# A change to a kernel

A Trainium2 kernel in raw Bass. Each change is traced through the code before it is run; then its result is given, and at the end why.

## The inputs

From the reference program:

~~~python
D_MODEL = 1024
BATCH = 1
SEQ = 256
DEPTH = 2
HEAD_DIM = 64
N_HEADS = D_MODEL // HEAD_DIM
SB_HEADS = N_HEADS // 2
NSA_HEADS = N_HEADS - SB_HEADS
NSA_KV_GROUPS = 2
FOX_HEADS = N_HEADS
CMP_LEN = 32
CMP_STRIDE = 16
SEL_LEN = 64
SEL_TOP = 16
WINDOW = 512
N_BRANCH = 3
Q_BLOCK = 128
ROPE_THETA = 500000.0
ROT_DIM = HEAD_DIM // 4
D_FF = 256 * ((8 * D_MODEL // 3 + 255) // 256)
CONV_WIDTH = 3
NORM_EPS = 1e-6
N_EVEN = (DEPTH + 1) // 2
N_ODD = DEPTH // 2
SB_W = SB_HEADS * HEAD_DIM
NSA_QW = NSA_HEADS * HEAD_DIM
NSA_KVW = NSA_KV_GROUPS * HEAD_DIM
EVEN_SPLITS = (SB_W, SB_W, SB_W, NSA_QW) + (NSA_KVW,) * 6 + (NSA_HEADS * N_BRANCH,)
EVEN_IN = sum(EVEN_SPLITS)
FOX_W = FOX_HEADS * HEAD_DIM
ODD_SPLITS = (FOX_W, FOX_W, FOX_W, FOX_HEADS)
ODD_IN = sum(ODD_SPLITS)
N_A_LAYERS = DEPTH // 2
N_B_LAYERS = DEPTH - N_A_LAYERS
D_FF_2 = 2816
A_HEADS = 8
A_KEY_DIM = 128
A_VAL_DIM = D_MODEL // A_HEADS
A_FORGET_DIM = A_HEADS * A_KEY_DIM
A_CHUNK = 64
B_GROUPS = 3
def setup_inputs(seed=0):
    out = dict(first_inputs(seed))
    for name, value in second_inputs(seed + 1).items():
        if name != "x":
            out[name + "_2"] = value
    return out
def setup_inputs(seed=0):
    import zlib
    import numpy as np
    out = dict(_drawn_inputs(seed))
    spreads = {}
    factors = {'ev_cmp_pos_k': 8.0, 'ffn_conv_b': 3.286, 'k_gain_2': 4.075, 'b_q_gain_2': 3.897}
    for name, (base, spread) in spreads.items():
        noise = np.random.default_rng([zlib.crc32(name.encode()), seed]).standard_normal(out[name].shape)
        drawn = base * np.exp(spread * noise) if base else spread * noise
        out[name] = jnp.asarray(drawn.astype(out[name].dtype))
    for name, factor in factors.items():
        out[name] = (out[name] * factor).astype(out[name].dtype)
    return out
~~~

## The kernel

This version passes the check below. Parts that the changes do not touch are left out, as marked.

~~~python
import math
from contextlib import ExitStack
import numpy as np
import concourse.bass as bass
from concourse import mybir
P = 128
T = 256
D = 1024
KT = D // P
DFF = 2816
CW = 256
NJ = DFF // CW
# ... lines 13 to 15 left out
DH = 64
N_CMP = 15
# ... lines 18 to 20 left out
U32 = mybir.dt.uint32
# ... lines 22 to 27 left out
GAIN_ROW = {"even": 0, "fox": 8, "conv0": 16, "conv1": 24, "final": 32, "kv": 40, "glu0": 48, "hgrn": 56,
            "glu1": 64, "glu2": 72, "dilated": 80, "glu3": 88}
ROW_OUT_GAIN, ROW_LB, ROW_KG, ROW_QG, VEC_ROWS = 96, 97, 113, 116, 119
CONV_ROWS = 4 * (DFF // P)
def constants():
    c = {}
    idx = np.arange(P)
# ... lines 35 to 52 left out
    c["causal"] = np.concatenate([np.zeros((P, P), np.float32), tri, tri], 1)
    st = (idx[:, None] < idx[None, :])
    one = np.ones((P, P), bool)
    keep = np.concatenate([st, one, st], 1)
    c["sb_negkeep"] = np.where(keep, -1.0, 0.0).astype(np.float32)
    c["sb_bias"] = np.where(keep, 0.0, NEG).astype(np.float32)
    c["suffix"] = (idx[:, None] >= idx[None, :]).astype(np.float32)
    tpos = (np.arange(2)[None, :, None] * P + idx[:, None, None])
# ... lines 61 to 71 stand in the diff
    sel[32 + np.arange(16), np.arange(16)] = -1.0
    c["selneg"] = sel
    c["dup16"] = (idx[None, :] == idx[:16, None] + 32 * (idx[None, :] >= 32)).astype(np.float32)
    u = np.arange(384)
    dist = 255 - u
    hot = np.zeros((32, 3, 384), np.float32)
    msk = np.zeros((16, 3, 384), np.float32)
# ... lines 79 to 101 left out
def build(nc, A, out, plan=PLAN):
    ctx = ExitStack()
    with ctx:
# ... lines 105 to 107 left out
        def sem(name):
            return ctx.enter_context(nc.semaphore(name))
# ... lines 110 to 113 left out
        xh = sb("xh", [P, KT, T], F32R)
        xl = sb("xl", [P, KT, T], F32R)
# ... lines 116 to 119 left out
        std_c, rs_c = sb("std_c", [P, 2]), sb("rs_c", [P, 2])
        vecs = sb("vecs", [P, VEC_ROWS])
        gain2 = sb("gain2", [P, KT])
        convv = sb("convv", [P, 2, CONV_ROWS])
        eps_c, one_c = sb("eps_c", [P, 1]), sb("one_c", [P, 1])
# ... lines 125 to 127 left out
        bank = [ctx.enter_context(nc.psum_tensor(f"bank{i}", [P, 512], F32)) for i in range(8)]
        arena_at = nc.sbuf_base
        arena = sb("arena", [P, ARENA])
        dk_r = nc.alloc_sbuf_tensor_at("dk_r", [P, 16, T], F32R, offset=arena_at)
        top = [0]
        def take(*shape, at=None):
            n = int(np.prod(shape))
            o = top[0] if at is None else at
            top[0] = o + n
            assert top[0] <= ARENA, top[0]
            v = arena[:, o:o + n]
            if len(shape) == 2:
                return v.rearrange("p (a b) -> p a b", a=shape[0])
            if len(shape) == 3:
                return v.rearrange("p (a b c) -> p a b c", a=shape[0], b=shape[1])
            return v
        layout = constants()[1]
        def block_consts(b):
            n = sum(w for _, w in layout[b].values())
            buf = take(n)
            return buf, {k: buf[:, o:o + w] for k, (o, w) in layout[b].items()}, sem(b + "_const_in")
        top[0] = 0
        DK, DV = take(24, T), take(2, 3 * D)
        F0 = top[0]
        vec_in = take(3, P)
        top[0] = ARENA - (8 + 6 + 1 + 1) * T
        sq, ssum, ssq, std_b = take(8, T), take(6, T), take(T), take(T)
        top[0] = F0
# ... lines 156 to 162 left out
        lo_ok = {"V": sem("lo_ok_v"), "P": sem("lo_ok_p")}
# ... lines 164 to 188 left out
        def cols(w, c0, n=CW):
            return ("cols", w, c0, n)
        W = {
            w: A[w] for w in ("ev_in", "ev_out", "od_in", "od_out", "hg_in", "hg_out", "kv", "dq", "do")
        }
        ffn_in, ffn_out = {}, {}
        for i, b in enumerate(("conv0", "conv1", "glu0", "glu1", "glu2", "glu3")):
            ffn_in[b], ffn_out[b] = A["ffn_in"][i], A["ffn_out"][i]
        streams = {
            "even": [cols("ev_in", CW * c) for c in (0, 2, 4, 8, 9, 10, 6, 7)] + [cols("ev_in", 2816, 24)]
            + [cols("ev_in", CW * c) for c in (1, 3, 5)]
# ... lines 200 to 206 stand in the diff
            + [cols("do", CW * c) for c in range(4)],
        }
        info = {}
        n_chunk = n_y = n_x = n_ff = n_st = n_xg = n_sq = 0
        def prep(block, y, after=None):
            nonlocal n_x, n_st, n_xg, n_sq
            r = {"y": y, "x0": n_x, "xg0": n_xg, "sq0": n_sq, "st": n_st, "kind": y if isinstance(y, str) else "add",
# ... lines 214 to 282 left out
        def hi_until(act, n):
            while done_hi[0] <= min(n, total_chunks - 1):
                split_hi(act, done_hi[0])
                done_hi[0] += 1
        def lo_until(dve, n):
            while done_lo[0] <= min(n, total_chunks - 1):
                if lo_by[done_lo[0]] == "V":
                    split_lo(dve, nc.vector, done_lo[0])
                done_lo[0] += 1
        def alpha(b):
            return 0.5 if b.startswith("glu") else 1.0
        before = {plan[i + 1] if i + 1 < len(plan) else "end": plan[i] for i in range(len(plan))}
# ... lines 295 to 302 left out
        class Soft:
            def __init__(self, units, ns, late, att, pt, nm, rr, copies, held=(), woven=False):
# ... lines 305 to 316 left out
                gates = sum(un.get("gate") is not None for un in units)
# ... lines 318 to 448 left out
                    rec_step(nc.vector.tensor_tensor(both[:, :, 2:4], both[:, :, 2:4], un["gate"], ALU.mult))
# ... lines 450 to 551 left out
        def pe_half(pe, n, B, mode, h, width=CW, first=None, tiles=None, acts=None, freed=False, ks=range(KT)):
# ... lines 553 to 574 left out
        def pe_chunk(pe, n, B, mode, width=CW, first=None, tiles=None, freed=False):
            for h in range(1 if mode == "fm" and width <= P else 2):
                pe_half(pe, n, B, mode, h, width, first, tiles, freed=freed)
        def pe_part_of(pe, n, B, h, ks, tiles, acts, order=tuple(range(KT))):
            if h == 0 and order[0] in ks:
                wait_split(pe, n)
                nc.tensor.matmul(B[:, :], zero16[:, :], zero16[:, :].unsqueeze(1).broadcast_to([1, 4, P]), start=True,
                                 stop=False, skip_group_check=True)
            wh, wl = slot(n, CW, hi), slot(n, CW, lo)
            e = slice(h * P, (h + 1) * P)
            for k in ks:
                tiles(k)
                last = product(B[:, h * T:(h + 1) * T], wh[:, k, e], wl[:, k, e], acts[0][:, k, :], acts[1][:, k, :],
                               False, k == order[-1], skip_group_check=True)
            if h == 1 and order[-1] in ks:
                last.then_inc(chunk_mul, 1)
        def pe_residual(pe, b, n0, tiles):
            for i in range(4):
                pe_chunk(pe, n0 + i, bank[4 + i], "fm", tiles=tiles if i == 0 else None, freed=i == 3)
        def first_xg(b):
            return info[b]["prep"]["xg0"]
        def ff_in(pe, j, par, n, F, first, it=None):
            if first is None:
                pe.wait_ge(ff_read, 2 * (F + j))
            for h in range(2):
                wait_split(pe, n + h, it)
                wh, wl = slot(n + h, of=hi), slot(n + h, of=lo)
                B = bank[2 * par + h]
# ... lines 603 to 645 left out
        def dve_ff_step(dve, b, j, par, F, first, conv, it=None):
# ... lines 647 to 698 left out
        def act_ff_step(act, b, j, par, F, first, conv, it=None):
# ... lines 700 to 709 left out
            else:
                layer, G = conv
                act.wait_ge(ff_conv, 3 * (G + j) + 3)
                for e in range(2):
                    last = nc.scalar.activation(ff_s[:, par, e, :], ff_c[:, par, e, :], ACT.Silu,
                                                bias=convv[:, layer, bass.ds(2 * j + (3 * (DFF // P) + e), 1)])
# ... lines 716 to 722 left out
        def ff_loop(eng, step, b, done, rescale=None):
# ... lines 724 to 741 left out
        def dve_prep(dve, b, scale):
# ... lines 743 to 750 left out
            for i in range(4):
                xs = x[:, 2 * i:2 * i + 2, :]
                if r["kind"] == "add":
                    kind, val = r["y"][i]
# ... lines 755 to 783 left out
            if b == FINAL:
# ... lines 785 to 787 left out
                nc.vector.tensor_tensor(fin_s[:, 4:6, :], fin_s[:, 0:2, :], fin_s[:, 2:4, :], ALU.add).then_inc(fin_dve, 1)
                dve.wait_ge(fin_dve, 2)
                nc.vector.tensor_tensor(fin_q, fin_s[:, 4, :], fin_s[:, 5, :], ALU.add).then_inc(fin_dve, 1)
            lo_until(dve, info[b]["c0"] + 3)
        def dve_rs(dve, b):
            st = info[b]["st"]
            dve.wait_ge(std_new, st)
            if b == FINAL:
                nc.vector.reciprocal(fin_rc, std_c[:, :])
                nc.vector.reciprocal(fin_rb, std_b[:, :]).then_inc(fin_dve, 1)
# ... lines 798 to 806 left out
                nc.vector.reciprocal(std_b[:, :], fin_vb).then_inc(fin_dve, 1)
                dve.wait_ge(fin_dve, 7)
                nc.vector.tensor_tensor(rs_c[:, :], std_c[:, :], fin_rc, ALU.mult)
                nc.vector.tensor_tensor(rs_b[:, :], std_b[:, :], fin_rb, ALU.mult).then_inc(rs_new, 1)
                dve.wait_ge(rs_new, st)
                return
            nc.vector.reciprocal(rs_c[:, :], std_c[:, :])
# ... lines 814 to 827 stand in the diff
            if r["kind"] == "regain" or outputs_in_xh(r):
                r["free0"] = n_free
                n_free += 3
        def act_prep(act, b):
            r = info[b]["prep"]
            if r["kind"] == "add" and r["y"][0][0] == "c":
                hi_until(act, r["y"][2][1] + 2 if b != "end" else total_chunks - 1)
# ... lines 835 to 838 left out
            by_tiles = r["kind"] == "regain" or outputs_in_xh(r)
            if info[b]["c0"] > 0 and not by_tiles:
                act.wait_ge(chunk_mul, info[b]["c0"] - 2)
            if b == plan[0]:
                hi_until(act, 0)
            for i in range(4):
                if r["kind"] != "regain":
                    act.wait_ge(x_new, r["x0"] + i + 1)
                if by_tiles:
                    act.wait_ge(*((xh_free, r["free0"] + i + 1) if i < 3 else (chunk_mul, info[b]["c0"])))
# ... lines 849 to 857 left out
            if b == FINAL:
                for t in range(KT):
                    nc.scalar.activation(fin_x2[:, t, :], x[:, t, :], ACT.Square,
                                         scale=vecs[:, GAIN_ROW["final"] + t:GAIN_ROW["final"] + t + 1]).then_inc(fin_act, 1)
# ... lines 862 to 869 left out
        def make_even():
            top[0] = 0
            top[0] = 16 * T
            out_h, out_l = dk_r[:, 0:8, :], dk_r[:, 8:16, :]
            SQ, SK, NQ = take(4, T), take(4, T), take(4, T)
# ... lines 875 to 877 left out
            KCV = take(2, T)
# ... lines 879 to 882 left out
            GT = take(2, 24)
# ... lines 884 to 902 left out
            consts, C, const_in = block_consts("even")
# ... lines 904 to 906 left out
            LK, AZ = take(4, 384), take(4, 384)
            pj_fm, pj_tm = sem("ev_fm"), sem("ev_tm")
# ... lines 909 to 923 left out
            gates = GT[:, :, :].rearrange("p t (e h b) -> p h e t b", e=2, b=3)
# ... lines 925 to 943 left out
            def sb_suffix(pe, grp):
                for i in range(4):
                    pe.wait_ge(lk_ok, 4 * grp + i + 1)
                    B, L = sb_bank(grp, i), LK[:, i, :]
# ... lines 948 to 1005 left out
            def halves(B):
                return B[:, :].rearrange("p (e t) -> p e t", e=2)
# ... lines 1008 to 1134 left out
            def out_part(pe, c, ks):
                for h in range(2):
                    if h == 0 and 0 in ks and c >= 2:
                        pe.wait_ge(*soft.at("o", c + 1))
                    pe_part_of(pe, n0 + 12 + c, bank[(3, 5, 6)[c]], h, ks, lambda k: pe.wait_ge(*of_tile(k)), (out_h, out_l),
                               tile_order)
# ... lines 1141 to 1332 left out
        def make_fox():
            top[0] = 0
            Q, KF, V = take(8, T), take(8, T), take(2, D)
# ... lines 1336 to 1378 left out
            def of_chunk(c):
                g, m = group_of(c)
                return (pj_tm, g + 1) if m == 2 else (pj_fm, 2 + 2 * g + m)
# ... lines 1382 to 1399 left out
            def out_part(c, h, ks):
                def run(pe):
                    if h == 0 and 0 in ks:
                        pe.wait_ge(*(of_chunk(12) if c == 0 else soft.at("masked", 16)))
                    pe_part_of(pe, n0 + 13 + c, bank[(3, 0, 1, 2)[c]], h, ks, lambda k: pe.wait_ge(*soft.at("o", k + 1)),
                               (out_h, out_l))
                return run
# ... lines 1407 to 1422 left out
            def pe_part(pe):
# ... lines 1424 to 1438 left out
            def dve_part(dve):
# ... lines 1440 to 1456 left out
                nc.vector.tensor_tensor(cum_r[32:48, :], bank[4][32:48, 0:T], cum_r[32:48, :].bitcast(F32),
                                        ALU.subtract).then_inc(cum_ok, 1)
                dve.wait_ge(const_in, 16)
                soft_dve(dve, soft)
            def act_part(act):
# ... lines 1462 to 1465 left out
                nc.scalar.activation(AB[0:16, :], AB[0:16, :], ACT.Exp, scale=-1.0).then_inc(f_abs, 1)
                act.wait_ge(f_abs, 2)
                nc.scalar.activation(AB[0:16, :], AB[0:16, :], ACT.Ln, bias=one_c[0:16, :]).then_inc(f_abs, 1)
                act.wait_ge(small_in, 16 * 3)
                nc.scalar.activation(sel_r[:, :], SEL_IN[:, :], ACT.Copy).then_inc(sel_ok, 1)
                act.wait_ge(rs_new, info["fox"]["st"])
# ... lines 1472 to 1474 left out
                nc.scalar.activation(cum_r[:, :], bank[4][:, 0:T], ACT.Copy).then_inc(cum_hi, 1)
                soft_act(act, soft)
            def act_ahead(act):
                act.dma_start(consts, A["consts_fox"]).then_inc(const_in, 16)
                act.dma_start(SEL_IN[:, :], A["selneg"]).then_inc(small_in, 16)
                act.dma_start(BF[0:16, :], A["b_f"]).then_inc(small_in, 16)
                act.dma_start(D16[0:16, :], A["dup16"]).then_inc(small_in, 16)
            assert top[0] <= F0
# ... lines 1483 to 1655 stand in the diff
                for c in range(4):
                    hi_until(act, n0 + c + 3)
                    act.wait_ge(pj_fm, c + 1)
# ... lines 1659 to 1716 stand in the diff
            s = {k: sem(f"{tag}_{k}") for k in ("lin", "sqr", "mean", "log", "rec", "done")}
            n0, st = info[tag]["c0"], info[tag]["st"]
            consts, C, const_in = block_c
            def mean(pe, c):
                if c == 0:
                    pe.wait_ge(const_in, 16)
                pe.wait_ge(s["sqr"], c + 1)
# ... lines 1724 to 1727 left out
            def pe_part(pe):
# ... lines 1729 to 1736 left out
            def dve_norm(dve, k):
                for k in (k, k + 1):
                    dve.wait_ge(s["rec"], k + 1)
                    d2 = dst[:, 2 * k:2 * k + 2, :]
                    nc.vector.scalar_tensor_tensor(d2, d2, gain(k // 4), tmp_r[k % 2], ALU.mult,
                                                   ALU.mult).then_inc(s["done"], 1)
            def dve_part(dve):
                rs2 = rs_b[:, :].unsqueeze(1).broadcast_to([P, 2, T])
                for c in range(12):
                    lo_until(dve, n0 + c + 2)
                    dve.wait_ge(chunk_mul, n0 + c + 1)
                    B = bank[c % 4][:, :].rearrange("p (e t) -> p e t", e=2)
# ... lines 1749 to 1764 left out
            def act_part(act):
# ... lines 1766 to 1777 left out
        def make_kv():
# ... lines 1779 to 1781 left out
            consts, C, const_in = block_consts("kv")
            n0 = info["kv"]["c0"]
            lin, sqr, mean_ok, log_ok, rec_ok, done = (sem("kv_" + k) for k in ("lin", "sqr", "mean", "log", "rec", "done"))
            small_in, rel_mm, rel_ok, v_ok = sem("kv_small_in"), sem("kv_rel_mm"), sem("kv_rel_ok"), sem("kv_v")
            def pe_part(pe):
# ... lines 1787 to 1821 left out
            def dve_part(dve):
                rs2 = rs_b[:, :].unsqueeze(1).broadcast_to([P, 2, T])
# ... lines 1824 to 1924 left out
            def take_out(dve, c, lows=True):
                if lows:
                    lo_until(dve, n0 + c + 2)
                dve.wait_ge(chunk_mul, n0 + c + 1)
                if c >= 6:
                    dve.wait_ge(*soft.at("qk", 3 * (2 * (c // 3) - 2)))
                d2, B, r2 = (turned_round(queries(c)),
                             *(v.rearrange("p e (a b) -> p e a b", a=2) for v in (
                                 bank_of(c)[:, :].rearrange("p (e t) -> p e t", e=2),
                                 rs_b[:, :].unsqueeze(1).broadcast_to([P, 2, T]))))
                nc.vector.tensor_tensor(d2, B, r2, ALU.mult).then_inc(lin, 1)
# ... lines 1936 to 1985 left out
            def out_part(c, h, ks):
                def run(pe):
                    if 0 < c and h == 0 and 0 in ks:
                        pe.wait_ge(*soft.at("masked", 48))
                    if c == 0 and h == 0 and 0 in ks:
                        pe.wait_ge(log_ok, 12)
                    pe_part_of(pe, n0 + 12 + c, bank[(3, 0, 1, 2)[c]], h, ks, lambda k: pe.wait_ge(*soft.at("o", k + 1)),
                               (out_h, out_l))
                return run
# ... lines 1995 to 2190 left out
ARENA = 25396
# ... lines 2192 to 2198 left out
    at = np.arange(2840)
# ... lines 2200 to 2204 left out
    whole = {"ev_in": ev_in, "ev_out": ev_out, "od_in": g["od_w_in"][0],
             "od_out": g["od_w_out"][0], "hg_in": g["a_w_in_2"][0], "hg_out": g["a_w_out_2"][0],
             "kv": g["w_kv_2"], "dq": g["b_w_q_2"][0], "do": g["b_w_o_2"][0]}
# ... lines 2208 to 2244 left out
~~~

## The check

Each version is built for the chip and then run in the instruction-level simulator with its race detector on. The run must end, and the outputs must be finite and agree with the reference within bounds. A version can fail by a data race, a semaphore race, a deadlock, NaN or inf, wrong values, a read of memory that it has not written, or a refusal by the build. The simulator fills memory that was never written with NaN and refuses most reads of bytes that still belong to an earlier tile.

## Change 1, to the kernel above

~~~diff
--- before.py
+++ after.py
@@ -61,11 +61,9 @@
     ok = (np.arange(N_CMP) * 16 + 31)[None, None, :] <= tpos
     c["cmp_bias"] = np.where(ok, 0.0, NEG).astype(np.float32).reshape(P, 2 * N_CMP)
     c["cmp_keep"] = ok.astype(np.float32).reshape(P, 2 * N_CMP)
-    lv = [np.eye(P, dtype=bool)]
-    for b in (64, 32, 16, 8, 4, 2, 1):
-        s, t = idx[:, None] // b, idx[None, :] // b
-        lv.append((s % 2 == 0) & (t == s + 1))
-    c["level"] = np.stack(lv, 1).astype(np.float32).reshape(P, 8 * P)
+    own, col = idx[:, None] % DH, np.arange(DH)[None, :]
+    lv = [own == col] + [(own // b % 2 == 0) & (col // b == own // b + 1) for b in (1, 2, 4, 8, 16, 32)]
+    c["level"] = np.stack(lv, 1).astype(np.float32).reshape(P, 7 * DH)
     c["block64"] = ((idx[:, None] // DH == idx[None, :] // DH) / np.float32(DH)).astype(np.float32)
     sel = np.zeros((P, 16), np.float32)
     sel[np.arange(16), np.arange(16)] = -1.0
@@ -200,7 +198,7 @@
             + [cols("ev_out", CW * c) for c in range(4)],
             "fox": [cols("od_in", 3072, 16)] + [cols("od_in", D * m + CW * g) for g in range(4) for m in range(3)]
             + [cols("od_out", CW * c) for c in range(4)],
-            "hgrn": [cols("hg_in", c0 + CW * c) for c0 in (D, 0, 3 * D, 2 * D) for c in range(4)]
+            "hgrn": [cols("hg_in", c0 + CW * c) for c0 in (D, 0, 2 * D, 3 * D) for c in range(4)]
             + [cols("hg_out", CW * c) for c in range(4)],
             "kv": [cols("kv", CW * (c // 2 + 12 * (c % 2))) for c in range(24)],
             "dilated": [cols("dq", CW * (4 * g + hg)) for hg in range(4) for g in range(3)]
@@ -814,14 +812,14 @@
             nc.vector.reciprocal(rs_b[:, :], std_b[:, :]).then_inc(rs_new, 1)
             dve.wait_ge(rs_new, st)
         def y_bank_of(b, i):
-            return bank[{"even": (3, 5, 6, 7), "fox": (3, 0, 1, 2),
+            return bank[{"even": (3, 5, 6, 7), "fox": (3, 0, 1, 2), "hgrn": (1, 0, 2, 4),
                          "dilated": (3, 0, 1, 2)}.get(info[b]["prep"]["after"], (4, 5, 6, 7))[i]]
         def dve_final(dve):
             for t in range(KT):
                 nc.vector.scalar_tensor_tensor(x[:, t, :], x[:, t, :], vecs[:, GAIN_ROW["final"] + t:GAIN_ROW["final"] + t + 1],
                                                fin_rb, ALU.mult, ALU.mult)
         def outputs_in_xh(r):
-            return r["kind"] == "add" and r["y"][0][0] == "c" and r["after"] not in ("even", "fox", "dilated")
+            return r["kind"] == "add" and r["y"][0][0] == "c" and r["after"] not in ("even", "fox", "hgrn", "dilated")
         n_free = 0
         for b in plan[1:]:
             r = info[b]["prep"]
@@ -1483,173 +1481,278 @@
             return {"pe": pe_part, "dve": dve_part, "act": act_part, "act_ahead": act_ahead}
         def make_hgrn():
             top[0] = 0
-            FP, SG, KK, Q, GG = (take(8, T) for _ in range(5))
-            LV = [take(8, T) for _ in range(2)]
-            V = take(2, D)
-            SA, SBt = take(8, T), take(8, P)
-            LB, OML = take(8), take(8)
-            OSQ, RN, OT = FP, LV[0], LV[1]
+            out_h, out_l = dk_r[:, 0:8, :], dk_r[:, 8:16, :]
+            FP, SG, KK = (take(8, T) for _ in range(3))
             consts, C, const_in = block_consts("hgrn")
             mean_e = take(P)
+            assert top[0] <= F0
+            Q, GG, QD = (take(8, T) for _ in range(3))
+            V = take(2, D)
+            W2, X2 = take(16, P), take(8, P)
+            FB = {1: SG}
+            for b in (2, 4, 8, 16, 32, 64):
+                FB[b] = take(8, T // b)
+            LB, OML = take(8), take(8)
+            assert top[0] <= ARENA - 16 * T
+            OSQ, RN, OT = take(4, T), take(4, T), take(4, T)
             mean_ok = sem("hg_mean_ok")
             pj_fm, pj_tm = sem("hg_fm"), sem("hg_tm")
             lb_d, lb_s, lb_o = sem("hg_lb_d"), sem("hg_lb_s"), sem("hg_lb_o")
-            sig, gate, lnf, silu, cum = sem("hg_sig"), sem("hg_gate"), sem("hg_ln"), sem("hg_silu"), sem("hg_cum")
-            d_k, d_q, l_e, l_k, l_q = sem("lv_dk"), sem("lv_dq"), sem("lv_exp"), sem("lv_k"), sem("lv_q")
-            l_mm, l_s = sem("lv_mm"), sem("lv_s")
+            sig, gate, silu = sem("hg_sig"), sem("hg_gate"), sem("hg_silu")
+            whole, qd, upd = sem("hg_whole"), sem("hg_qd"), sem("hg_upd")
+            l_mm, l_s, l_c = sem("lv_mm"), sem("lv_s"), sem("lv_c")
             o_h, o_l = sem("hg_o_h"), sem("hg_o_l")
             o_mm, o_sq, o_mean, o_rn, o_n, o_g = (sem("hg_o_mm"), sem("hg_o_sq"), sem("hg_o_mean"), sem("hg_o_rn"),
                                                   sem("hg_o_n"), sem("hg_o_g"))
             n0 = info["hgrn"]["c0"]
             st = info["hgrn"]["st"]
-            blocks = [128, 64, 32, 16, 8, 4, 2, 1]
-            groups = [("diag", 0, t, hh) for t in range(2) for hh in range(2)]
-            groups += [("cross", 0, 1, hh) for hh in range(2)]
-            groups += [("level", l, t, hh) for l in range(1, 8) for t in range(2) for hh in range(2)]
-            by_level = [groups[0:4], groups[4:6]] + [groups[6 + 4 * l:10 + 4 * l] for l in range(7)]
-            first_of = [0, 4] + [6 + 4 * l for l in range(7)]
-            def level_pe(pe, l):
-                if l == 0:
-                    pe.wait_ge(silu, 4)
-                    pe.wait_ge(gate, 16)
+            kinds = (0, 1, 2, 4, 8, 16, 32, 64, 128)
+            NS = len(kinds)
+            def chunk_bank(c):
+                return bank[c % 3]
+            def of_chunk(c):
+                return (pj_fm, c + 1) if c < 8 else (pj_tm, c - 7) if c < 12 else (pj_fm, c - 3)
+            def step_bank(g):
+                return bank[4 + g % 2]
+            def taken(g):
+                grp, k = divmod(g, NS)
+                return (l_s, 7 * grp + k + 1) if k < 7 else (l_c, 2 * grp + k - 6)
+            def pe_step(pe, g):
+                grp, k = divmod(g, NS)
+                b = kinds[k]
+                if g >= 2:
+                    pe.wait_ge(*taken(g - 2))
+                if k == 0:
+                    pe.wait_ge(silu, 2 * grp + 2)
+                    pe.wait_ge(gate, 8 * grp + 8)
+                elif k == 1:
+                    pe.wait_ge(qd, grp + 1)
                 else:
-                    pe.wait_ge(l_k, l)
-                    pe.wait_ge(l_q, l)
-                for i, (kind, lv, t, hh) in enumerate(by_level[l]):
-                    g = first_of[l] + i
-                    if g >= 3:
-                        pe.wait_ge(l_s, g - 2)
-                    B = bank[4 + g % 3]
-                    for k in range(4):
-                        hd = 4 * hh + k
-                        tt = slice(t * P, (t + 1) * P)
-                        if kind == "diag":
-                            lhs, rhs = KK[:, hd, tt], Q[:, hd, tt]
-                        elif kind == "cross":
-                            lhs, rhs = LV[0][:, hd, 0:P], LV[0][:, hd, P:T]
-                        else:
-                            lhs = rhs = LV[lv % 2][:, hd, tt]
-                        last = nc.tensor.matmul(B[:, k * P:(k + 1) * P], lhs, rhs, start=True, stop=True)
-                    last.then_inc(l_mm, 1)
+                    pe.wait_ge(upd, 7 * grp + k - 1)
+                B, q = step_bank(g), Q if k == 0 else QD
+                for i in range(4):
+                    hd = 4 * grp + i
+                    if b == 128:
+                        last = nc.tensor.matmul(B[:, i * P:(i + 1) * P], KK[:, hd, 0:P], q[:, hd, P:T], start=True, stop=True)
+                        continue
+                    for t in range(2):
+                        o = slice((2 * i + t) * DH, (2 * i + t + 1) * DH)
+                        if b == 64:
+                            last = nc.tensor.matmul(B[0:DH, o], KK[:, hd, t * P:t * P + DH], q[:, hd, t * P + DH:(t + 1) * P],
+                                                    start=True, stop=True)
+                            continue
+                        for j in range(2):
+                            at = slice(t * P + j * DH, t * P + (j + 1) * DH)
+                            last = nc.tensor.matmul(B[j * DH:(j + 1) * DH, o], KK[:, hd, at], q[:, hd, at], start=True,
+                                                    stop=True)
+                last.then_inc(l_mm, 1)
+            def dve_step(dve, g):
+                grp, k = divmod(g, NS)
+                b = kinds[k]
+                if k < 8:
+                    dve.wait_ge(l_mm, g + 1)
+                if k < 7:
+                    B = step_bank(g)[:, :].rearrange("p (s t) -> p s t", t=DH)
+                    dst = W2[:, 8 * grp:8 * grp + 8, 0:DH]
+                    m = C["level"][:, k * DH:(k + 1) * DH]
+                    if k == 0:
+                        ins = nc.vector.tensor_tensor(dst, B, m.unsqueeze(1).broadcast_to([P, 8, DH]), ALU.mult)
+                    else:
+                        dve.wait_ge(l_s, 7 * grp + k)
+                        ins = nc.vector.copy_predicated(dst, m.bitcast(U32).unsqueeze(1).broadcast_to([P, 8, DH]), B)
+                    ins.then_inc(l_s, 1)
+                hs = slice(4 * grp, 4 * grp + 4)
+                if 1 <= k < 7:
+                    n = 4 * T // (2 * b)
+                    kv, qv = [v[:, hs, :].rearrange("p h (n two b) -> p (h n) two b", two=2, b=b) for v in (KK, QD)]
+                    f = FB[b][:, hs, :].rearrange("p h (n two) -> p (h n) two", two=2)
+                    nc.vector.tensor_tensor(kv[:, :, 0, :], kv[:, :, 0, :], f[:, :, 1:2].broadcast_to([P, n, b]), ALU.mult)
+                    nc.vector.tensor_tensor(qv[:, :, 1, :], qv[:, :, 1, :], f[:, :, 0:1].broadcast_to([P, n, b]),
+                                            ALU.mult).then_inc(upd, 1)
+                elif k == 7:
+                    kv, qv = KK[:, hs, 0:DH], QD[:, hs, P + DH:T]
+                    nc.vector.tensor_tensor(kv, kv, FB[64][:, hs, 1:2].broadcast_to([P, 4, DH]), ALU.mult)
+                    nc.vector.tensor_tensor(qv, qv, FB[64][:, hs, 2:3].broadcast_to([P, 4, DH]), ALU.mult).then_inc(upd, 1)
+            def act_step(act, g):
+                grp, k = divmod(g, NS)
+                if k < 7:
+                    return
+                act.wait_ge(l_mm, g + 1)
+                if k == 7:
+                    nc.scalar.activation(W2[0:DH, 8 * grp:8 * grp + 8, DH:P], step_bank(g)[0:DH, :].rearrange(
+                        "p (s t) -> p s t", t=DH), ACT.Copy).then_inc(l_c, 1)
+                else:
+                    nc.scalar.activation(X2[:, 4 * grp:4 * grp + 4, :], step_bank(g)[:, :].rearrange(
+                        "p (h t) -> p h t", t=P), ACT.Copy).then_inc(l_c, 1)
+            def out_bank(p):
+                return bank[6 + p % 2]
+            def pe_values(pe, grp):
+                pe.wait_ge(pj_tm, 2 * grp + 2)
+                pe.wait_ge(l_c, 2 * grp + 2)
+                if grp:
+                    pe.wait_ge(o_n, 2)
+                def rows(p, r, start):
+                    for e in range(2):
+                        hd = 2 * p + e
+                        for t in range(2):
+                            o = out_bank(p)[:, e * T + t * P + r:e * T + (t + 1) * P]
+                            nc.tensor.matmul(o, V[r:r + DH, t, hd * P:(hd + 1) * P], W2[r:r + DH, 2 * hd + t, 0:P - r],
+                                             start=start and e == 0 and t == 0, stop=False, skip_group_check=True)
+                def across(p):
+                    for e in range(2):
+                        hd = 2 * p + e
+                        last = nc.tensor.matmul(out_bank(p)[:, e * T + P:(e + 1) * T], V[:, 0, hd * P:(hd + 1) * P],
+                                                X2[:, hd, :], start=False, stop=e == 1, skip_group_check=True)
+                    last.then_inc(o_mm, 1)
+                p = 2 * grp
+                rows(p, 0, True)
+                rows(p + 1, DH, True)
+                rows(p, DH, False)
+                across(p)
+                rows(p + 1, 0, False)
+                across(p + 1)
+            mean_bank = (3, 3, 3, 5)
+            def pe_mean(pe, p):
+                pe.wait_ge(o_sq, p + 1)
+                pe.wait_ge(mean_ok, 1)
+                if p in (1, 2):
+                    pe.wait_ge(o_rn, p)
+                nc.tensor.matmul(bank[mean_bank[p]][:, :], mean_e[:, :], OSQ[:, 2 * (p % 2):2 * (p % 2) + 2, :], start=True,
+                                 stop=True).then_inc(o_mean, 1)
+            def act_square(act, p):
+                act.wait_ge(o_mm, p + 1)
+                nc.scalar.activation(OSQ[:, 2 * (p % 2):2 * (p % 2) + 2, :], halves(out_bank(p)), ACT.Square).then_inc(o_sq, 1)
+            def act_root(act, p):
+                act.wait_ge(o_mean, p + 1)
+                nc.scalar.activation(RN[:, 2 * (p % 2):2 * (p % 2) + 2, :], halves(bank[mean_bank[p]]), ACT.Sqrt,
+                                     bias=eps_c[:, :]).then_inc(o_rn, 1)
+            def dve_norm(dve, p):
+                two = slice(2 * (p % 2), 2 * (p % 2) + 2)
+                dve.wait_ge(o_rn, p + 1)
+                nc.vector.reciprocal(RN[:, two, :], RN[:, two, :]).then_inc(o_n, 1)
+                dve.wait_ge(o_n, 2 * p + 1)
+                nc.vector.scalar_tensor_tensor(OT[:, two, :], halves(out_bank(p)), vecs[:, ROW_OUT_GAIN:ROW_OUT_GAIN + 1],
+                                               RN[:, two, :], ALU.mult, ALU.mult).then_inc(o_n, 1)
+            def dve_gate(dve, p):
+                two = slice(2 * (p % 2), 2 * (p % 2) + 2)
+                dve.wait_ge(silu, 5 + p)
+                dve.wait_ge(o_n, 2 * p + 2)
+                nc.vector.tensor_tensor(OT[:, two, :], OT[:, two, :], GG[:, 2 * p:2 * p + 2, :], ALU.mult).then_inc(o_g, 1)
+            def act_high(act, p):
+                act.wait_ge(o_g, p + 1)
+                nc.scalar.activation(out_h[:, 2 * p:2 * p + 2, :], OT[:, 2 * (p % 2):2 * (p % 2) + 2, :],
+                                     ACT.Copy).then_inc(o_h, 1)
+            def dve_low(dve, p):
+                dve.wait_ge(o_h, p + 1)
+                two = slice(2 * p, 2 * p + 2)
+                nc.vector.tensor_tensor(out_l[:, two, :], OT[:, 2 * (p % 2):2 * (p % 2) + 2, :], out_h[:, two, :].bitcast(F32),
+                                        ALU.subtract).then_inc(o_l, 1)
+            def halves(B):
+                return B[:, :].rearrange("p (e t) -> p e t", e=2)
+            def out_part(pe, c, ks):
+                for h in range(2):
+                    if h == 0 and 0 in ks:
+                        pe.wait_ge(*of_chunk((13, 15, 14)[c]))
+                    pe_part_of(pe, n0 + 16 + c, bank[(1, 0, 2)[c]], h, ks, lambda k: pe.wait_ge(o_l, k // 2 + 1),
+                               (out_h, out_l))
             def pe_part(pe):
-                done = 0
-                for c in range(16):
+                for c in range(6):
                     if c == 2:
                         pe_stats(pe, "hgrn")
-                    if c >= 4:
-                        pe.wait_ge(pj_fm, min(c - 3, 12))
-                    pe_chunk(pe, n0 + c, bank[c % 4], "tm" if c >= 12 else "fm",
-                             first=first_xg("hgrn") if c == 0 else None)
-                    if c >= 9 and done < 9:
-                        level_pe(pe, done)
-                        done += 1
-                for l in range(done, 9):
-                    level_pe(pe, l)
-                pe.wait_ge(pj_tm, 4)
-                pe.wait_ge(l_s, len(groups))
-                pe.wait_ge(mean_ok, 1)
-                for p in range(4):
-                    for e in range(2):
-                        hd = 2 * p + e
-                        o = bank[p][:, e * T:(e + 1) * T]
-                        nc.tensor.matmul(o, V[:, 0, hd * P:(hd + 1) * P], SA[:, hd, :], start=True, stop=False)
-                        last = nc.tensor.matmul(o[:, P:T], V[:, 1, hd * P:(hd + 1) * P], SBt[:, hd, :], start=False,
-                                                stop=True)
-                    last.then_inc(o_mm, 1)
-                for p in range(4):
-                    pe.wait_ge(o_sq, p + 1)
-                    nc.tensor.matmul(bank[4 + p][:, :], mean_e[:, :], OSQ[:, 2 * p:2 * p + 2, :], start=True,
-                                     stop=True).then_inc(o_mean, 1)
-                pe_residual(pe, "hgrn", n0 + 16, lambda k: pe.wait_ge(o_l, k // 2 + 1))
+                    if c >= 3:
+                        pe.wait_ge(*of_chunk(c - 3))
+                    pe_chunk(pe, n0 + c, chunk_bank(c), "fm", first=first_xg("hgrn") if c == 0 else None)
+                for i in range(20):
+                    c, h = 6 + i // 2, i % 2
+                    if h == 0:
+                        pe.wait_ge(*of_chunk(c - 3))
+                    pe_half(pe, n0 + c, chunk_bank(c), "tm" if 8 <= c < 12 else "fm", h)
+                    if i == 9:
+                        pe_values(pe, 0)
+                    if i < 2 * NS:
+                        pe_step(pe, i)
+                    if i in (11, 12):
+                        pe_mean(pe, i - 11)
+                    if i == 18:
+                        pe_values(pe, 1)
+                for p in (2, 3):
+                    pe_mean(pe, p)
+                for c in range(3):
+                    out_part(pe, c, range(4))
+                for k in (4, 6):
+                    for c in range(3):
+                        out_part(pe, c, (k, k + 1))
+                for h in range(2):
+                    pe_half(pe, n0 + 19, bank[4], "fm", h, acts=(out_h, out_l))
             def dve_part(dve):
                 rs2 = rs_b[:, :].unsqueeze(1).broadcast_to([P, 2, T])
                 nc.vector.memset(mean_e[:, :], 1.0 / P).then_inc(mean_ok, 1)
                 def evac(c):
-                    lo_until(dve, n0 + c + 2)
                     dve.wait_ge(chunk_mul, n0 + c + 1)
-                    B = bank[c % 4][:, :].rearrange("p (e t) -> p e t", e=2)
-                    dst = (FP, Q, GG)[c // 4][:, 2 * (c % 4):2 * (c % 4) + 2, :]
-                    nc.vector.tensor_tensor(dst, B, rs2, ALU.mult).then_inc(pj_fm, 1)
+                    dst = {0: FP, 1: Q, 3: GG}[c // 4][:, 2 * (c % 4):2 * (c % 4) + 2, :]
+                    nc.vector.tensor_tensor(dst, halves(chunk_bank(c)), rs2, ALU.mult).then_inc(pj_fm, 1)
+                def gates(c):
+                    for hd in (2 * c, 2 * c + 1):
+                        dve.wait_ge(sig, 2 * c + 2)
+                        nc.vector.tensor_scalar(SG[:, hd, :], SG[:, hd, :], OML[:, hd:hd + 1], LB[:, hd:hd + 1], ALU.mult,
+                                                ALU.add).then_inc(gate, 1)
+                        nc.vector.tensor_scalar(KK[:, hd, :], KK[:, hd, :], OML[:, hd:hd + 1], None,
+                                                ALU.mult).then_inc(gate, 1)
+                def decayed(grp):
+                    dve.wait_ge(silu, 2 * grp + 2)
+                    hs = slice(4 * grp, 4 * grp + 4)
+                    nc.vector.tensor_tensor(QD[:, hs, :], Q[:, hs, :], SG[:, hs, :], ALU.mult).then_inc(qd, 1)
                 nc.vector.tensor_tensor(LB[:, :], vecs[:, ROW_LB:ROW_LB + 8], vecs[:, ROW_LB + 8:ROW_LB + 16],
                                         ALU.subtract).then_inc(lb_d, 1)
                 dve.wait_ge(lb_s, 1)
                 nc.vector.tensor_scalar(OML[:, :], LB[:, :], -1.0, 1.0, ALU.mult, ALU.add).then_inc(lb_o, 1)
                 dve.wait_ge(lb_o, 1)
+                lo_until(dve, n0 + 2)
                 for c in range(4):
                     evac(c)
-                for hd in range(8):
-                    dve.wait_ge(sig, 2 * (hd // 2) + 2)
-                    nc.vector.tensor_scalar(SG[:, hd, :], SG[:, hd, :], OML[:, hd:hd + 1], LB[:, hd:hd + 1], ALU.mult,
-                                            ALU.add).then_inc(gate, 1)
-                    nc.vector.tensor_scalar(KK[:, hd, :], KK[:, hd, :], OML[:, hd:hd + 1], None,
-                                            ALU.mult).then_inc(gate, 1)
-                for c in range(4, 8):
-                    evac(c)
-                dve.wait_ge(lnf, 1)
-                for hd in range(8):
-                    nc.vector.tensor_tensor_scan(FP[:, hd, :], one_c[:, :].broadcast_to([P, T]), SG[:, hd, :], 0.0, ALU.mult,
-                                                 ALU.add).then_inc(cum, 1)
-                dve.wait_ge(cum, 8)
-                evac(8)
-                def diff(l):
-                    b, buf = blocks[l], LV[l % 2]
-                    if l >= 2:
-                        dve.wait_ge(l_mm, first_of[l])
-                    cv = FP[:, :, :].rearrange("p h (n two b) -> p (h n) two b", two=2, b=b)
-                    lv = buf[:, :, :].rearrange("p h (n two b) -> p (h n) two b", two=2, b=b)
-                    ref = cv[:, :, 1, 0:1].broadcast_to([P, 8 * T // (2 * b), b])
-                    nc.vector.tensor_tensor(lv[:, :, 0, :], ref, cv[:, :, 0, :], ALU.subtract).then_inc(d_k, 1)
-                def keys(l):
-                    b, buf = blocks[l], LV[l % 2]
-                    dve.wait_ge(l_e, l + 1)
-                    kv = KK[:, :, :].rearrange("p h (n two b) -> p (h n) two b", two=2, b=b)
-                    lv = buf[:, :, :].rearrange("p h (n two b) -> p (h n) two b", two=2, b=b)
-                    nc.vector.tensor_tensor(lv[:, :, 0, :], lv[:, :, 0, :], kv[:, :, 0, :], ALU.mult).then_inc(l_k, 1)
-                def take_out(l):
-                    for i, (kind, lv, t, hh) in enumerate(by_level[l]):
-                        g = first_of[l] + i
-                        dve.wait_ge(l_mm, g + 1)
-                        B = bank[4 + g % 3][:, :].rearrange("p (h t) -> p h t", h=4)
-                        hs = slice(4 * hh, 4 * hh + 4)
-                        dst = SBt[:, hs, :] if t and kind != "cross" else SA[:, hs, 0:P]
-                        m = C["level"][:, lv * P:(lv + 1) * P]
-                        if kind == "diag":
-                            ins = nc.vector.tensor_tensor(dst, B, m.unsqueeze(1).broadcast_to([P, 4, P]), ALU.mult)
-                        elif kind == "cross":
-                            ins = nc.vector.tensor_copy(SA[:, hs, P:T], B)
-                        else:
-                            ins = nc.vector.copy_predicated(dst, m.bitcast(U32).unsqueeze(1).broadcast_to([P, 4, P]), B)
-                        ins.then_inc(l_s, 1)
-                more = [9, 10, 11]
+                    lo_until(dve, n0 + c + 3)
+                    if c >= 1:
+                        gates(c - 1)
+                evac(4)
+                gates(3)
+                lo_until(dve, n0 + 7)
+                dve.wait_ge(gate, 16)
+                for m, b in enumerate((2, 4, 8, 16, 32, 64)):
+                    f = FB[b // 2][:, :, :].rearrange("p h (n two) -> p (h n) two", two=2)
+                    if m >= 1:
+                        dve.wait_ge(whole, m)
+                    nc.vector.tensor_tensor(FB[b][:, :, :].rearrange("p h n -> p (h n)"), f[:, :, 0], f[:, :, 1],
+                                            ALU.mult).then_inc(whole, 1)
+                evac(5)
+                decayed(0)
+                dve.wait_ge(whole, 6)
                 dve.wait_ge(const_in, 16)
-                diff(0)
-                for l in range(8):
-                    keys(l)
-                    if more:
-                        evac(more.pop(0))
-                    lo_until(dve, n0 + l + 11)
-                    take_out(l)
-                    if l + 1 < 8:
-                        diff(l + 1)
-                take_out(8)
-                def outputs_low(p):
-                    dve.wait_ge(o_h, p + 1)
-                    two = slice(2 * p, 2 * p + 2)
-                    nc.vector.tensor_tensor(xl[:, two, :], OT[:, two, :], xh[:, two, :].bitcast(F32),
-                                            ALU.subtract).then_inc(o_l, 1)
-                for p in range(4):
-                    dve.wait_ge(o_rn, 5 + p)
-                    dst = OT[:, 2 * p:2 * p + 2, :]
-                    nc.vector.scalar_tensor_tensor(dst, bank[p][:, :].rearrange("p (e t) -> p e t", e=2),
-                                                   vecs[:, ROW_OUT_GAIN:ROW_OUT_GAIN + 1], RN[:, 2 * p:2 * p + 2, :],
-                                                   ALU.mult, ALU.mult).then_inc(o_n, 1)
-                    dve.wait_ge(o_n, p + 1)
-                    nc.vector.tensor_tensor(dst, dst, GG[:, 2 * p:2 * p + 2, :], ALU.mult).then_inc(o_g, 1)
-                    if p >= 1:
-                        outputs_low(p - 1)
-                outputs_low(3)
+                for i in range(20):
+                    c, h = 6 + i // 2, i % 2
+                    if i < 2 * NS:
+                        dve_step(dve, i)
+                    if i == 4:
+                        decayed(1)
+                    if h == 0:
+                        lo_until(dve, n0 + c + 2)
+                    elif c < 8 or c >= 12:
+                        evac(c)
+                    if i in (13, 14):
+                        dve_norm(dve, i - 13)
+                    if i in (15, 17):
+                        dve_gate(dve, (i - 15) // 2)
+                    if i in (16, 18):
+                        dve_low(dve, (i - 16) // 2)
+                lo_until(dve, n0 + 18)
+                dve_norm(dve, 2)
+                dve_gate(dve, 2)
+                dve_norm(dve, 3)
+                dve_low(dve, 2)
+                dve_gate(dve, 3)
+                dve_low(dve, 3)
+            def act_ahead(act):
+                act.dma_start(consts, A["consts_hgrn"]).then_inc(const_in, 16)
             def act_part(act):
-                act.dma_start(consts, A["consts_hgrn"]).then_inc(const_in, 16)
                 hi_until(act, n0 + 2)
                 act.wait_ge(lb_d, 1)
                 nc.scalar.activation(LB[:, :], LB[:, :], ACT.Sigmoid).then_inc(lb_s, 1)
@@ -1659,58 +1762,47 @@
                     two = slice(2 * c, 2 * c + 2)
                     nc.scalar.activation(SG[:, two, :], FP[:, two, :], ACT.Sigmoid).then_inc(sig, 1)
                     nc.scalar.activation(KK[:, two, :], FP[:, two, :], ACT.Sigmoid, scale=-1.0).then_inc(sig, 1)
-                act.wait_ge(gate, 15)
-                nc.scalar.activation(SG[:, :, :], SG[:, :, :], ACT.Ln).then_inc(lnf, 1)
-                for c in range(4):
-                    hi_until(act, n0 + c + 7)
-                    act.wait_ge(pj_fm, 5 + c)
-                    nc.scalar.activation(Q[:, 2 * c:2 * c + 2, :], Q[:, 2 * c:2 * c + 2, :], ACT.Silu).then_inc(silu, 1)
+                def silu_of(c):
+                    dst, n = (Q, c + 1) if c < 8 else (GG, c - 3)
+                    act.wait_ge(pj_fm, n)
+                    two = slice(2 * (c % 4), 2 * (c % 4) + 2)
+                    nc.scalar.activation(dst[:, two, :], dst[:, two, :], ACT.Silu).then_inc(silu, 1)
                 act.wait_ge(rs_new, st)
+                hi_until(act, n0 + 7)
+                silu_of(4)
+                silu_of(5)
                 def v_out(c):
                     act.wait_ge(chunk_mul, n0 + c + 1)
                     for t in range(2):
-                        last = nc.scalar.activation(V[:, t, (c - 12) * CW:(c - 11) * CW],
-                                                    bank[c % 4][:, t * CW:(t + 1) * CW], ACT.Copy, scale=rs_c[:, t:t + 1])
+                        last = nc.scalar.activation(V[:, t, (c - 8) * CW:(c - 7) * CW],
+                                                    chunk_bank(c)[:, t * CW:(t + 1) * CW], ACT.Copy, scale=rs_c[:, t:t + 1])
                     last.then_inc(pj_tm, 1)
-                for l in range(8):
-                    hi_until(act, n0 + l + 11)
-                    act.wait_ge(d_k, l + 1)
-                    act.wait_ge(d_q, l + 1)
-                    nc.scalar.activation(LV[l % 2][:, :, :], LV[l % 2][:, :, :], ACT.Exp).then_inc(l_e, 1)
-                    if 4 <= l:
-                        v_out(12 + l - 4)
-                act.wait_ge(pj_fm, 12)
-                nc.scalar.activation(GG[:, :, :], GG[:, :, :], ACT.Silu).then_inc(silu, 1)
-                for p in range(4):
-                    act.wait_ge(o_mm, p + 1)
-                    nc.scalar.activation(OSQ[:, 2 * p:2 * p + 2, :], bank[p][:, :].rearrange("p (e t) -> p e t", e=2),
-                                         ACT.Square).then_inc(o_sq, 1)
-                for p in range(4):
-                    act.wait_ge(o_mean, p + 1)
-                    nc.scalar.activation(RN[:, 2 * p:2 * p + 2, :], bank[4 + p][:, :].rearrange("p (e t) -> p e t", e=2),
-                                         ACT.Ln, bias=eps_c[:, :]).then_inc(o_rn, 1)
-                for p in range(4):
-                    act.wait_ge(o_rn, p + 1)
-                    nc.scalar.activation(RN[:, 2 * p:2 * p + 2, :], RN[:, 2 * p:2 * p + 2, :], ACT.Exp,
-                                         scale=-0.5).then_inc(o_rn, 1)
-                for p in range(4):
-                    act.wait_ge(o_g, p + 1)
-                    nc.scalar.activation(xh[:, 2 * p:2 * p + 2, :], OT[:, 2 * p:2 * p + 2, :], ACT.Copy).then_inc(o_h, 1)
-            def pool_part(pool):
-                for l in range(8):
-                    b, buf = blocks[l], LV[l % 2]
-                    cv = FP[:, :, :].rearrange("p h (n two b) -> p (h n) two b", two=2, b=b)
-                    lv = buf[:, :, :].rearrange("p h (n two b) -> p (h n) two b", two=2, b=b)
-                    qv = Q[:, :, :].rearrange("p h (n two b) -> p (h n) two b", two=2, b=b)
-                    ref = cv[:, :, 1, 0:1].broadcast_to([P, 8 * T // (2 * b), b])
-                    pool.wait_ge(cum, 8)
-                    if l >= 2:
-                        pool.wait_ge(l_mm, first_of[l])
-                    nc.gpsimd.tensor_tensor(lv[:, :, 1, :], cv[:, :, 1, :], ref, ALU.subtract).then_inc(d_q, 1)
-                    pool.wait_ge(silu, 4)
-                    pool.wait_ge(l_e, l + 1)
-                    nc.gpsimd.tensor_tensor(lv[:, :, 1, :], lv[:, :, 1, :], qv[:, :, 1, :], ALU.mult).then_inc(l_q, 1)
-            return {"pe": pe_part, "dve": dve_part, "act": act_part, "pool": pool_part}
+                for i in range(20):
+                    c, h = 6 + i // 2, i % 2
+                    if h == 0:
+                        hi_until(act, n0 + c + 2)
+                    elif 8 <= c < 12:
+                        v_out(c)
+                    else:
+                        silu_of(c)
+                    if i < 2 * NS:
+                        act_step(act, i)
+                    if i == 10:
+                        act_square(act, 0)
+                        act_square(act, 1)
+                    if i in (11, 12):
+                        act_root(act, i - 11)
+                    if i in (15, 17):
+                        act_high(act, (i - 15) // 2)
+                    if i == 18:
+                        act_square(act, 2)
+                        act_square(act, 3)
+                act_root(act, 2)
+                act_root(act, 3)
+                hi_until(act, n0 + 18)
+                act_high(act, 2)
+                act_high(act, 3)
+            return {"pe": pe_part, "dve": dve_part, "act": act_part, "act_ahead": act_ahead}
         def turned_round(v):
             return v.rearrange("p e (a b) -> p e a b", a=2)[:, :, :, ::-1]
         def make_head_norm(tag, dst, gain, tmp_sq, tmp_r, block_c, reverse=False):
~~~

### Trace

1. Hunks in order.
 - `constants`: `level` becomes seven [P, 64] masks.
 - `streams["hgrn"]`: the third and fourth projections swap, 2D before 3D.
 - `y_bank_of`: hgrn gets banks (1, 0, 2, 4). `outputs_in_xh` now excludes hgrn.
 - `make_hgrn`: new arena layout, outputs in `dk_r`, chunk banks 0-2, step banks 4/5, value banks 6/7, mean banks 3/5. New semaphores are `whole`, `qd`, `upd`, `l_c`.
 - The logarithm, cumulative sum and Pool part go; in-place products of gates replace them. `consts` moves to `act_ahead`.

2. Stream swap. Chunks 8-11 now carry 2D in mode "tm", and `v_out` writes `V` at `(c - 8) * CW`. Chunks 12-15 carry 3D, and `evac` uses `{0: FP, 1: Q, 3: GG}[c // 4]`. `pj_fm` reaches 8 at chunk 7 and 9 at chunk 12; `of_chunk(12)` is c-3 = 9. These agree.

3. Space, in fp32 columns. FP, SG, KK take 6144; constants 7*64 = 448 if `level` is alone; `mean_e` 128. The total is 6720, below F0 = 24*256 + 6144 = 12288. Q, GG, QD bring 12864, V 14912, W2 16960, X2 17984, FB (8*252 = 2016) 20000, LB/OML 20016. The bound is 25396 - 4096 = 21300, so 1284 columns (5136 bytes) remain. OSQ, RN, OT end at 23088, below `std_b` at 25140. RN and OT overlay `sq`, but `act_root(0)` follows ACT's wait on `rs_new`.

4. Does `out_h`/`out_l` overwrite live data? `dk_r` covers columns 0-4095, which are FP and SG. FP is last read by the sigmoids on ACT, and ACT writes `out_h` at i=15 after waiting `o_g` 1 from DVE, which had waited `sig` 8 in `gates(3)`. SG is last read by the b=1 update of group 1, at g=10 on DVE; `out_l` is first written by DVE at i=16. DVE's waits on `l_mm` in between show `upd` 8 was reached, because `pe_step(11)` waits `upd` 7+2-1 = 8. Closed.

5. Arithmetic of the levels. Step 0 uses Q; step 1 uses QD = Q*f and the pair mask b=1. After it, even keys are multiplied by `f[1]` and odd queries by `f[0]`. At b=2 the key reaches its block end and the query starts from its block start, as required; the same holds up to 32. For b=64, W2[0:64, slot, 64:128] receives first-half sources. Then keys 0-63 take FB[64] entry 1 and queries 192-255 take entry 2, which is what `across` needs. Mask row is idx%64 (source), column is target. Slots 8*grp+2i+t equal 2*hd+t. Values agree.

6. Hazards of the in-place updates. `dve_step(g)` waits `l_mm` g+1 before rewriting KK/QD, so PE's read is finished. PE's step k waits `upd` 7*grp+k-1: k=2 waits 1, k=8 waits 7, group 1 k=8 waits 14. DVE read-after-write between levels is closed because `l_mm` g+1 follows that `upd`. `copy_predicated` waits `l_s` 7*grp+k for the previous W2 write. `whole` chains each FB product, and `wait_ge(whole, 6)` precedes the updates.

7. Step banks. g uses bank 4+g%2 and waits `taken(g-2)`: g=9 waits taken(7) = `l_c` 1, g=17 waits taken(15) = `l_s` 14. Output chunk 19 uses bank 4, last read at g=16 (`l_c` 3), and `pe_values(1)` waits `l_c` 4. Mean 3 uses bank 5, last read at g=17 under the same wait.

8. `pe_values` accumulation. `start` is set only on the first matmul per bank. It clears the whole bank's bits over all four quadrants, and later ones overwrite where clear and add where set, as the Trainium skill's PSUM page states. For p+1, r=64 goes first and fills columns 64-127 of each half-slice; the r=0 pass then adds there and overwrites the rest. The page warns about two row tiles in one bank at once. Rows 0-63 into bank 6 are followed by rows 64-127 into bank 7, and only then rows 64-127 into bank 6. The TensorE page gives completion in program order, and a later matmul in the same row tile follows its predecessor; `across` with K=128 separates the rest.

9. Does `pe.wait_ge(o_n, 2)` cover bank 7? Each `dve_norm` adds 2, so 2 covers only norm(0) on bank 6, while `pe_values(1)` also writes bank 7, read by norm(1). DVE issues norm(1) at i=14. `pe_step(17)`, ahead of `pe_values(1)` on PE, waits `l_s` 14, from `dve_step(15)`, and `upd` 14, from `dve_step(16)`. Both come after norm(1) on DVE. The PSUM page calls the VectorE queue strict FIFO, and the vector page says the next op waits for the pipe to drain, so that read has ended. The missing count is supplied through another semaphore.

10. OSQ, RN, OT halves. `act_square(2)` rewrites OSQ slot 0 after `act_root(0)` saw `o_mean` 1. `act_root(3)` rewrites RN slot 1 after `o_mean` 4, hence after step 9's waits. norm(2) rewrites OT slot 0 after `dve_low(0)` saw `o_h` 1. Bank 3 reuse waits `o_rn` 1 and 2.

11. Deadlock trial. i=1: PE waits `qd` 1, from decayed(0), after evac(5) and silu 2. i=4: decayed(1) waits silu 4, given by ACT at i=3 after evac(7). i=9: PE waits `l_c` 2 from ACT i=8 and `pj_tm` 2 from i=7. i=11: PE waits `o_sq` 1 from ACT i=10, fed by PE i=9. i=15: gate(0) waits silu 5, from ACT i=13. i=18: squares 2 and 3 wait `o_mm` 4 from PE i=18. Tail: PE waits `pj_fm` 12 from evac(15), and splits through n0+18 precede the last highs and lows; low(3) gives `o_l` 4. Chunk 19's split lies in the next prep, whose `hi_until` asks for n0+21; its DVE counterpart is left out. No cycle appears.

12. Final banks and prep. Out parts wait chunks 13, 15, 14, whose banks are 1, 0, 2; `y_bank_of` matches. `xh` is last read by chunk 15, and the next prep waits `chunk_mul` c0-2 = n0+18.

13. `act_ahead` writes constants at 6144-6591, below F0 as asserted; its caller is left out, so the printed lines show no overlap. The riskiest new access is the bank 7 rewrite, closed by `l_s` 14 and DVE order. The forecast is a pass, with residual doubt on that indirect order and the unseen caller.

Verdict before the run: it passes the check (chance of passing: 77 in 100).

### Result

The version failed with a data race.

~~~text
PsumBankConflict: PSUM bank conflict (core 0): PE WRITE(bank6) and the earlier PE WRITE(bank6) both use PSUM bank 6, partitions 0-31, and nothing orders them: the earlier instruction is PE instruction #7398 and engine PE is only synchronized with PE instructions through #7370. PSUM collision: two Tensor Engine matmuls from different row tiles (stationary operands at SBUF partitions 0 and 64, tiling mode 64x128) write the same PSUM bank quadrant (partitions 0-127 and 0-127) without ordering. The PE array runs different row tiles of one tiling mode concurrently; on trn2 this is NRT error 1004 (PSUM_COLLISION) at 4 or more fp32 columns per matmul and silently wrong sums at 1-2 columns.
Prior Instruction I-8525 :  PE Matmult out=[dt.float32@bank6_set+384:[[512, 128], [1, 128]]] in=[dt.float32@arena_set+15296:[[25396, 64], [1, 128]], dt.float32@arena_set+14016:[[25396, 64], [1, 128]]] start_tensor_calc=False stop_tensor_calc=False tile_size=(64, 128) tile_position=(0, 0) 
Current Instruction I-8530 :  PE Matmult out=[dt.float32@bank6_set+64:[[512, 128], [1, 64]]] in=[dt.float32@arena_set+1640256:[[25396, 64], [1, 64]], dt.float32@arena_set+1638208:[[25396, 64], [1, 128]]] start_tensor_calc=False stop_tensor_calc=False tile_size=(64, 128) tile_position=(64, 0) 
~~~

## Trying a fix

Step 8 saw the hazard but closed it with program order, which the message rejects. The earlier write, I-8525 at `bank6_set+384` on tile (0, 0), is the last matmul of `rows(p, 0, True)`: `e` = 1, `t` = 1, `W2` slot 3 at column 15296. The current write, I-8530 at `bank6_set+64` on tile (64, 0), is the first of `rows(p, DH, False)`. Only four bank 7 matmuls, from `rows(p + 1, DH, True)`, stand between, with no wait. Change 1's interleaving of the two row halves in `pe_values` set this off. This repair makes PE wait for completion of the first half. Bank 7 has the same slip in reverse order, DH then 0. One wait for both first passes, before `rows(p, DH, False)`, mends both banks in both groups.

~~~diff
--- before.py
+++ after.py
@@ -1502,4 +1502,5 @@
             whole, qd, upd = sem("hg_whole"), sem("hg_qd"), sem("hg_upd")
             l_mm, l_s, l_c = sem("lv_mm"), sem("lv_s"), sem("lv_c")
+            row_mm = sem("hg_row_mm")
             o_h, o_l = sem("hg_o_h"), sem("hg_o_l")
             o_mm, o_sq, o_mean, o_rn, o_n, o_g = (sem("hg_o_mm"), sem("hg_o_sq"), sem("hg_o_mean"), sem("hg_o_rn"),
@@ -1597,6 +1598,9 @@
                         for t in range(2):
                             o = out_bank(p)[:, e * T + t * P + r:e * T + (t + 1) * P]
-                            nc.tensor.matmul(o, V[r:r + DH, t, hd * P:(hd + 1) * P], W2[r:r + DH, 2 * hd + t, 0:P - r],
-                                             start=start and e == 0 and t == 0, stop=False, skip_group_check=True)
+                            last = nc.tensor.matmul(o, V[r:r + DH, t, hd * P:(hd + 1) * P],
+                                                    W2[r:r + DH, 2 * hd + t, 0:P - r],
+                                                    start=start and e == 0 and t == 0, stop=False, skip_group_check=True)
+                    if start:
+                        last.then_inc(row_mm, 1)
                 def across(p):
                     for e in range(2):
@@ -1608,4 +1612,5 @@
                 rows(p, 0, True)
                 rows(p + 1, DH, True)
+                pe.wait_ge(row_mm, 2 * grp + 2)
                 rows(p, DH, False)
                 across(p)
~~~

Each group adds exactly two counts to `row_mm`, one from each first pass, so the waits for 2 and 4 count every increment issued so far and leave none to race. All increments precede their wait on PE, so no deadlock arises. Both second passes then follow completed first passes. `across` uses all 128 rows, another tiling mode than the 64-row passes, and the message names only tiles of one mode. The remaining doubt is a later fault hidden by this one, such as the bank 7 rewrite. Chance of passing: 77 in 100.

The patched version passed the check.

The pass confirms that completion of both first passes before either second pass is enough for the check; the patched version was not run on a chip. The patch cures the fault: `row_mm` counts 2 and 4 are real completions. The message names bank 6 alone. On bank 7 `across(p)`, which uses all 128 rows, stands between the two passes; the failing run ended at bank 6, so no run here shows the slip that the text before the patch gives that bank. It gives up one overlap, since the second pass on bank 6 also waits for the first on bank 7. `pe.wait_ge(o_n, 2)` still names only `dve_norm(0)`, and a count of 4 would name both bank reads directly.

## Why change 1 failed

The Trainium skill's PSUM page states the deciding rule: different row tiles may not access one bank at the same time, and software must synchronize them. Queue order alone is not that synchronization.

Before the change, each value matmul read all 128 partitions of `V` and of `SA` or `SBt`, so these matmuls gave no bank writes from two row tiles of one mode.

The page gives error 1004 for overlapping writes of this width. Whether these overlap on a chip is unclear: the late pass queues behind four 64-column matmuls of its own row tile, and the TensorE page says matmuls complete in program order. That timing was not run.

The trace in hindsight. Step 8 went wrong. It reached the exact place and cited the warning, then closed it with "The TensorE page gives completion in program order, and a later matmul in the same row tile follows its predecessor". Program-order completion does not keep two row tiles from running together. Matmuls into another bank are spacing, not a wait. The printed sequence `rows(p, 0, True)`, `rows(p + 1, DH, True)`, `rows(p, DH, False)` has no `wait_ge` inside, which showed the gap before the run.

The step also let `across` with K=128 separate the two passes on bank 7. No rule that it cited states that as an order, and the wait in the patched version covers that bank too.

Step 9 leaned partly on the VectorE pipe drain as proof that `dve_norm(1)` had ended. The vector page says the drain is not a visibility fence and that an op not held starts earlier. The patched version leaves `pe.wait_ge(o_n, 2)` as it was; the passing simulator run settles nothing for the chip there.

To carry over. When matmuls of one tiling mode from different row tiles write the same quadrant of one PSUM bank, as when a contraction is split into partition halves, look for a completion wait or an explicit drain between the writes from the two row tiles. Issue order, program-order completion or matmuls placed between them do not meet the rule.
